# A change to a kernel

A Trainium2 kernel in Tile. Each change is traced through the code before it is run; then its result is given, and at the end why.

## The inputs

From the reference program:

~~~python
D_MODEL = 1024
BATCH = 1
SEQ = 2048
DEPTH = 1
MIX_WIDTH = D_MODEL
ATTN_HEAD_DIM = 64
ATTN_WIDTH = MIX_WIDTH // 2
ATTN_HEADS = ATTN_WIDTH // ATTN_HEAD_DIM
ATTN_KV_HEADS = ATTN_HEADS // 4
ATTN_KV_WIDTH = ATTN_KV_HEADS * ATTN_HEAD_DIM
WINDOW = 128
ATTN_BLOCK = 128
HGRN_KEY_DIM = 128
HGRN_WIDTH = MIX_WIDTH - ATTN_WIDTH
HGRN_HEADS = HGRN_WIDTH // HGRN_KEY_DIM
HGRN_VAL_DIM = HGRN_WIDTH // HGRN_HEADS
HGRN_KEY_WIDTH = HGRN_HEADS * HGRN_KEY_DIM
CHUNK = 64
IN_SPLITS = (ATTN_WIDTH, ATTN_KV_WIDTH, ATTN_KV_WIDTH, HGRN_KEY_WIDTH, HGRN_KEY_WIDTH, HGRN_WIDTH, HGRN_WIDTH)
IN_COLS = sum(IN_SPLITS)
IN_OFFSETS = tuple(int(s) for s in np.cumsum(IN_SPLITS)[:-1])
D_FF = ((8 * D_MODEL) // 3 + 255) // 256 * 256
CONV_WIDTH = 3
N_MOD = 6
EPS = 1e-6
kernel_name = "hymba_style_swa_sink_hgrn2_convffn_adaln"
_drawn_inputs = setup_inputs
def setup_inputs(seed: int = 0) -> dict:
    key = jax.random.key(seed)
    ks = jax.random.split(key, 18)
    f32 = jnp.float32
    def normal(k, shape, scale):
        return jax.random.normal(k, shape, f32) * scale
    def gain(k, shape):
        return 1.0 + 0.05 * jax.random.normal(k, shape, f32)
    return {
        "x": normal(ks[0], (BATCH, SEQ, D_MODEL), 1.0),
        "c": normal(ks[1], (BATCH, D_MODEL), 1.0),
        "ada_w": normal(ks[2], (DEPTH, D_MODEL, N_MOD * D_MODEL), 0.5 * D_MODEL ** -0.5),
        "ada_b": normal(ks[3], (DEPTH, N_MOD * D_MODEL), 0.02),
        "mix_norm_g": gain(ks[4], (DEPTH, D_MODEL)),
        "w_in": normal(ks[5], (DEPTH, D_MODEL, IN_COLS), D_MODEL ** -0.5),
        "b_in": normal(ks[6], (DEPTH, IN_COLS), 0.02),
        "attn_sinks": normal(ks[7], (DEPTH, ATTN_HEADS), 0.5),
        "attn_out_g": gain(ks[8], (DEPTH, ATTN_WIDTH)),
        "hgrn_lb_logits": normal(ks[9], (DEPTH + 1, HGRN_KEY_WIDTH), 0.5),
        "hgrn_out_g": gain(ks[10], (DEPTH, HGRN_WIDTH)),
        "w_out": normal(ks[11], (DEPTH, MIX_WIDTH, D_MODEL), MIX_WIDTH ** -0.5),
        "ffn_norm_g": gain(ks[12], (DEPTH, D_MODEL)),
        "w_up": normal(ks[13], (DEPTH, D_MODEL, 2 * D_FF), D_MODEL ** -0.5),
        "conv_w": normal(ks[14], (DEPTH, CONV_WIDTH, D_FF), CONV_WIDTH ** -0.5),
        "conv_b": normal(ks[15], (DEPTH, D_FF), 0.02),
        "w_down": normal(ks[16], (DEPTH, D_FF, D_MODEL), D_FF ** -0.5),
        "final_norm_g": gain(ks[17], (D_MODEL,)),
    }
def setup_inputs(seed=0):
    import zlib
    import numpy as np
    out = dict(_drawn_inputs(seed))
    spreads = {}
    factors = {'mix_norm_g': 4.266,
     'b_in': 4.078,
     'attn_sinks': 200.0,
     'attn_out_g': 25.741,
     'hgrn_lb_logits': 8.0,
     'hgrn_out_g': 7.74,
     'ffn_norm_g': 4.108,
     'conv_b': 26.143}
    for name, (base, spread) in spreads.items():
        noise = np.random.default_rng([zlib.crc32(name.encode()), seed]).standard_normal(out[name].shape)
        drawn = base * np.exp(spread * noise) if base else spread * noise
        out[name] = __import__('jax').numpy.asarray(drawn.astype(out[name].dtype))
    for name, factor in factors.items():
        out[name] = (out[name] * factor).astype(out[name].dtype)
    return out
~~~

## The kernel

This version passes the check below. Parts that the changes do not touch are left out, as marked.

~~~python
from contextlib import ExitStack
import concourse.bass as bass
import concourse.tile as tile
from concourse import mybir
from concourse.masks import make_identity
from concourse._compat import with_exitstack
F32 = mybir.dt.float32
F32R = mybir.dt.float32r
I32 = mybir.dt.int32
U32 = mybir.dt.uint32
AF = mybir.ActivationFunctionType
ALU = mybir.AluOpType
# ... lines 13 to 15 left out
P = 128
D = 1024
KT = D // P
T = 2048
NB = T // P
EPS = 1e-6
GT = 512
NG = T // GT
BPG = GT // P
HT = 1024
# ... lines 26 to 29 left out
def kernel_body(ctx, tc, x, c, ada_w, ada_b, mix_norm_g, w_in, b_in, attn_sinks, attn_out_g,
# ... lines 31 to 33 left out
    V, S, G, TE, SY = nc.vector, nc.scalar, nc.gpsimd, nc.tensor, nc.sync
# ... lines 35 to 37 left out
    wout_v = w_out[0].rearrange("(k p) n -> p k n", p=P)
    wup_v = w_up[0].rearrange("(k p) n -> p k n", p=P)
    wdn_v = w_down[0]
    const = ctx.enter_context(tc.tile_pool(name="const", bufs=1))
    dram = ctx.enter_context(tc.tile_pool(name="dram", bufs=1, space=DRAM))
    psp = ctx.enter_context(tc.tile_pool(name="psp", bufs=1, space=PSUM))
    mix_d = [dram.tile([P, BPG, KT, P], F32, name=f"mix_d{i}") for i in range(NG)]
    x1_d = [dram.tile([P, D], F32, name=f"x1_d{i}") for i in range(NB)]
    h2_d = [dram.tile([P, KT, HT], F32, name=f"h2_d{i}") for i in range(T // HT)]
    act_d = [[dram.tile([P, HT], F32, name=f"act_d{i}_{ff}") for ff in range(NFF)] for i in range(T // HT)]
    mod_d = dram.tile([16, P], F32, name="mod_d")
    BANKS = {"mm": 3, "hg": 2, "at": 2, "tp": 1}
    def bank(name, tag):
        return psp.tile([P, 512], F32, tag=tag, bufs=BANKS[tag], name=name)
    turn = [0]
    def spare(name, tags=("hg", "hg", "at", "at")):
        turn[0] += 1
        return bank(name, tags[turn[0] % len(tags)])
    wp = ctx.enter_context(tc.tile_pool(name="wp", bufs=3))
# ... lines 57 to 63 stand in the diff
    V.memset(ones, 1.0)
    mhalf = const.tile([P, 8], F32, name="mhalf")
    V.memset(mhalf, -0.5)
    cols = const.tile([P, 208], F32, name="cols")
    names = {}
    def load_rows(eng, dst, specs, base):
        r = 0
        for nm, src, n, view in specs:
            d = dst[r:r + n, :]
            if view is not None:
# ... lines 74 to 80 left out
    def col(nm, i=0, n=1):
# ... lines 82 to 85 left out
    def mod_piece(raw, t, ps, eng):
        if eng is TE:
            n, rhs = KT, cond
        else:
            eng.tensor_tensor(out=raw, in0=raw, in1=cond.unsqueeze(2).broadcast_to([P, KT, P]), op=ALU.mult)
            for n in (4, 2):
                eng.tensor_tensor(out=raw[:, 0:n, :], in0=raw[:, 0:n, :], in1=raw[:, n:2 * n, :], op=ALU.add)
            rhs = ones
        for k in range(n):
            TE.matmul(ps[:, 0:1], lhsT=raw[:, k, :], rhs=rhs[:, k:k + 1], start=k == 0, stop=k == n - 1)
        V.tensor_tensor(out=modc[:, t:t + 1], in0=ps[:, 0:1], in1=col("ada_b", t), op=ALU.add)
    def mod_ab(slot, gname, shift0, scale0, k0, n):
        ks_ = slice(k0, k0 + n)
        V.scalar_tensor_tensor(out=abm[:, slot, ks_], in0=modc[:, scale0 + k0:scale0 + k0 + n], scalar=1.0,
                               in1=col(gname, k0, n), op0=ALU.add, op1=ALU.mult)
        V.tensor_copy(out=abm[:, slot + 1, ks_], in_=modc[:, shift0 + k0:shift0 + k0 + n])
    def rstd_of(pool, ss, n, width, nm):
        v = pool.tile([P, n], F32, tag="rs_v", bufs=4, name=f"rv_{nm}")
        G.tensor_scalar(out=v, in0=ss, scalar1=1.0 / width, scalar2=EPS, op0=ALU.mult, op1=ALU.add)
        r = pool.tile([P, n], F32, tag="rs_r", bufs=4, name=f"rr_{nm}")
        G.tensor_tensor(out=r, in0=v, in1=mhalf[:, 0:n], op=ALU.pow)
        return r
    def split(src, hi, lo, hi_eng=None, lo_eng=None):
        if hi_eng is V:
            V.tensor_copy(out=hi, in_=src)
        else:
            S.activation(hi, src, AF.Copy)
        (lo_eng or V).tensor_tensor(out=lo, in0=src, in1=hi.bitcast(F32), op=ALU.subtract)
    def norm_rows(pool, xt, nm, tag, bufs):
        ss = pool.tile([P, 2], F32, tag="ss", bufs=4, name=f"ss_{nm}")
        for i in range(2):
            junk = pool.tile([P, 512], F32, tag=tag, bufs=bufs, name=f"junk_{nm}_{i}")
            S.activation(junk, xt[:, i * 512:(i + 1) * 512], AF.Square, accum_out=ss[:, i:i + 1])
        V.tensor_tensor(out=ss[:, 0:1], in0=ss[:, 0:1], in1=ss[:, 1:2], op=ALU.add)
        return rstd_of(pool, ss[:, 0:1], 1, D, nm)
    def modulate_k(pool, xn, slot, k, hhi, hlo, nm, tag, bufs, ps, hi_eng=None):
        for b in range(BPG):
            TE.transpose(ps[:, b * P:(b + 1) * P], xn[b][:, k * P:(k + 1) * P], ident)
        hf = pool.tile([P, GT], F32, tag=tag, bufs=bufs, name=f"hf_{nm}_{k}")
        S.activation(hf, ps, AF.Identity, scale=abm[:, slot, k:k + 1], bias=abm[:, slot + 1, k:k + 1])
        split(hf, hhi[:, k, :], hlo[:, k, :], hi_eng)
    def mm3(ps, lh, ll, rh, rl, first, last):
# ... lines 128 to 136 stand in the diff
        rA = su.tile([P, P], F32, name="rA")
        rc = su.tile([KT, P], F32, name="rc")
        SY.dma_start(out=rc, in_=rows_of(c[0]))
        nA = load_rows(S, rA, [
            ("ada_b", rows_of(ada_b[0]), 48, None),
            ("mix_g", rows_of(mix_norm_g[0]), 8, None),
            ("b_in", rows_of(b_in[0]), 22, None),
        ], 0)
        psC = bank("rowsC", "tp")
        TE.transpose(psC[:, 0:KT], rc, ident[0:KT, 0:KT])
        cond = const.tile([P, KT], F32, name="cond")
        S.activation(cond, psC[:, 0:KT], AF.Sigmoid)
        V.tensor_tensor(out=cond, in0=psC[:, 0:KT], in1=cond, op=ALU.mult)
# ... lines 150 to 156 stand in the diff
            ada0[t] = su.tile([P, KT, P], F32, tag="ada0", bufs=8, name=f"ada0_{t}")
            SY.dma_start(out=ada0[t], in_=ada_v[:, :, t * P:(t + 1) * P])
        xs += [load_x(b) for b in range(BPG)]
        load_ada0(KT)
        load_ada0(0)
        psA = bank("rowsA", "tp")
# ... lines 163 to 169 stand in the diff
                V.tensor_scalar(out=t, in0=t, scalar1=r, scalar2=None, op0=ALU.mult)
        def new_h(nm):
            return (hp_.tile([P, KT, GT], F32R, tag="hhi", name=f"hhi_{nm}"),
                    hp_.tile([P, KT, GT], F32R, tag="hlo", name=f"hlo_{nm}"))
        def load_w(c0, nm):
            r = w_raw([P, KT, P], nm)
            SY.dma_start(out=r, in_=win_v[:, :, c0:c0 + P])
            w = w_tiles([P, KT, P], nm)
            split(r, w[0], w[1])
            return w
        def load_wi(pp, nm):
            c0 = 1792 + pp * 256
            ws = []
            for q in range(2):
                r = w_raw([P, 4, 256], f"{nm}_{q}")
                SY.dma_start(out=r, in_=win_v[:, 4 * q:4 * q + 4, c0:c0 + 256])
                w = w_tiles([P, 4, 256], f"{nm}_{q}")
                split(r, w[0], w[1])
                ws.append(w)
            return ws
        def load_wq(pp, nm):
            ws = [w_tiles([P, KT, P], f"{nm}_{jj}") for jj in range(2)]
            for q in range(2):
                kq = slice(4 * q, 4 * q + 4)
                r = w_raw([P, 4, 2, P], f"{nm}_{q}")
                for kvg in range(2):
                    c0 = kvg * 256 + pp * P
                    SY.dma_start(out=r[:, :, kvg, :], in_=win_v[:, kq, c0:c0 + P])
                for jj in range(2):
                    wh, wl = (t[:, kq, :].rearrange("p k (g e) -> p k g e", g=2) for t in ws[jj])
                    split(r[:, :, :, jj * 64:(jj + 1) * 64], wh, wl)
            return ws
        units = []
        for g in range(NG):
            def add(key, fn, a):
                units.append(((g,) + key, fn, a, f"w{g}_" + "_".join(str(e) for e in key)))
# ... lines 206 to 218 left out
            for h in range(4):
                add(("hg", h), load_w, 2304 + h * P)
        index = {u[0]: n for n, u in enumerate(units)}
        loaded = []
        def weights(*key, ahead=2):
            n = index[key]
            while len(loaded) < min(n + 1 + ahead, len(units)):
                _, fn, a, nm = units[len(loaded)]
                loaded.append(fn(a, nm))
# ... lines 228 to 231 left out
        for i, c0 in enumerate(first_cols):
            r = w_raw([P, KT, P], f"w0_{i}")
            SY.dma_start(out=r, in_=win_v[:, :, c0:c0 + P])
            if i < 2:
                w = w_tiles([P, KT, P], f"w0_{i}")
            else:
                w = (su.tile([P, KT, P], F32R, name=f"w0h_{i}"), su.tile([P, KT, P], F32R, name=f"w0l_{i}"))
            split(r, w[0], w[1], lo_eng=G if i % 2 else V)
            w0.append(w)
        for b in range(BPG):
            norm_x(xs[b], b)
        hh = new_h("0")
        ps0 = [bank(f"ps0_{i}", "mm" if i < 3 else "hg") for i in range(4)]
        def first_mod(k):
            if k > 0:
                load_ada0(KT + k)
                load_ada0(k)
            mod_piece(ada0[KT + k], KT + k, bank(f"mod_ps{KT + k}", "at"), V)
# ... lines 250 to 256 stand in the diff
        for k in range(KT):
            if k + 1 < KT:
                first_h(k + 1)
            if k + 2 < KT:
                first_mod(k + 2)
            for i in range(4):
                mm3(ps0[i], w0[i][0][:, k, :], w0[i][1][:, k, :], hh[0][:, k, :], hh[1][:, k, :], k == 0, k == KT - 1)
        weights(0, "i", 0, ahead=0)
        rB = su.tile([P, P], F32, name="rB")
        nB = load_rows(SY, rB, [
# ... lines 267 to 274 left out
        psB = bank("rowsB", "tp")
        TE.transpose(psB[:, 0:nB], rB[0:nB, :], ident[0:nB, 0:nB])
        V.tensor_copy(out=cols[:, nA:nA + nB], in_=psB[:, 0:nB])
        lbt = su.tile([P, 4, 4], F32, name="lbt")
        V.tensor_tensor(out=lbt[:, 0, :], in0=col("lb", 0, 4), in1=col("lb", 4, 4), op=ALU.max)
        V.tensor_tensor(out=lbt[:, 1, :], in0=col("lb", 0, 4), in1=lbt[:, 0, :], op=ALU.subtract)
        V.tensor_tensor(out=lbt[:, 2, :], in0=col("lb", 4, 4), in1=lbt[:, 0, :], op=ALU.subtract)
        S.activation(lbt[:, 1:3, :], lbt[:, 1:3, :], AF.Exp)
        V.tensor_tensor(out=lbt[:, 2, :], in0=lbt[:, 1, :], in1=lbt[:, 2, :], op=ALU.add)
        V.reciprocal(out=lbt[:, 2, :], in_=lbt[:, 2, :])
        lbc = m1.tile([P, 4], F32, name="lbc")
        V.tensor_tensor(out=lbc, in0=lbt[:, 1, :], in1=lbt[:, 2, :], op=ALU.mult)
        omc = m1.tile([P, 4], F32, name="omc")
        V.tensor_scalar(out=omc, in0=lbc, scalar1=-1.0, scalar2=1.0, op0=ALU.mult, op1=ALU.add)
        sink = m1.tile([P, 8], F32, name="sink")
        SY.dma_start(out=sink, in_=attn_sinks[0].partition_broadcast(P))
        nsink = m1.tile([P, 8], F32, name="nsink")
        V.tensor_scalar(out=nsink, in0=sink, scalar1=-1.0, scalar2=None, op0=ALU.mult)
        bi_bc = m1.tile([P, 512], F32, name="bi_bc")
        SY.dma_start(out=bi_bc, in_=b_in[0, 1792:2304].partition_broadcast(P))
        ip = su.tile([P, P], I32, name="ip")
        G.iota(ip, pattern=[[0, P]], base=0, channel_multiplier=1)
        it = su.tile([P, P], I32, name="it")
        G.iota(it, pattern=[[1, P]], base=0, channel_multiplier=0)
        ix = su.tile([P, P], I32, name="ix")
        V.tensor_tensor(out=ix, in0=ip, in1=it, op=ALU.bitwise_xor)
        fx = su.tile([P, P], F32, name="fx")
        V.tensor_copy(out=fx, in_=ix)
        fp = su.tile([P, P], F32, name="fp")
        V.tensor_copy(out=fp, in_=ip)
        ft = su.tile([P, P], F32, name="ft")
        V.tensor_copy(out=ft, in_=it)
        mc_q = m1.tile([P, P], U32, name="mc_q")
        V.tensor_tensor(out=mc_q, in0=ft, in1=fp, op=ALU.is_le)
        mc_s = m1.tile([P, P], F32, name="mc_s")
        V.tensor_tensor(out=mc_s, in0=fp, in1=ft, op=ALU.is_le)
        mp_s = m1.tile([P, P], F32, name="mp_s")
        V.tensor_tensor(out=mp_s, in0=fp, in1=ft, op=ALU.is_gt)
        up_s = su.tile([P, P], F32, name="up_s")
# ... lines 314 to 320 stand in the diff
        def bc4(m):
# ... lines 322 to 327 stand in the diff
        def mod_end():
            for k in range(KT):
                mod_ab(2, "ffn_g", 24, 32, k, 1)
            gp = bank("gates_t", "tp")
            TE.transpose(gp[0:8, 0:P], modc[:, 16:24], ident)
            TE.transpose(gp[0:8, P:2 * P], modc[:, 40:48], ident)
            grow = m1.tile([8, 2, P], F32, name="grow")
            V.tensor_copy(out=grow, in_=gp[0:8, 0:2 * P].rearrange("p (a b) -> p a b", a=2))
            for i in range(2):
                SY.dma_start(out=mod_d[8 * i:8 * i + 8, :], in_=grow[:, i, :])
        for g in range(NG):
            hhi, hlo = hh
# ... lines 340 to 346 stand in the diff
                        mod_end()
            def proj(w, name):
                ps = bank(name, "mm")
                for k in range(KT):
                    mm3(ps, w[0][:, k, :], w[1][:, k, :], hhi[:, k, :], hlo[:, k, :], k == 0, k == KT - 1)
                return ps
            def proj_i():
                i_tok = mt.tile([P, BPG, 512], F32, tag="i_tok", bufs=1, name=f"itok_{g}")
                for pp in range(2):
                    ws = weights(g, "i", pp)
                    for bp in range(2):
                        ps = bank(f"ps_i{g}_{pp}_{bp}", "mm").rearrange("p (a b) -> p a b", a=2)
# ... lines 359 to 365 left out
                        V.tensor_tensor(out=i_tok[:, 2 * bp:2 * bp + 2, cs], in0=ps,
                                        in1=bi_bc[:, cs].unsqueeze(1).broadcast_to([P, 2, 256]), op=ALU.add)
                return i_tok
            def proj_attn():
                ps = proj(weights(g, "k", 0), f"ps_k{g}")
# ... lines 371 to 377 stand in the diff
                    TE.transpose(ps[:, b * P:(b + 1) * P], vT[:, b * P:(b + 1) * P], ident)
                v_tok = mt2.tile([P, BPG, P], F32, tag="v_tok", name=f"vtok_{g}")
                V.tensor_copy(out=v_tok, in_=ps.rearrange("p (a b) -> p a b", a=BPG))
                qT = []
                for pp in range(2):
                    ws = weights(g, "qp", pp)
                    for jj in range(2):
                        j = 2 * pp + jj
                        ps = proj(ws[jj], f"ps_q{g}_{j}")
                        t = mt2.tile([P, GT], F32, tag=f"qT{j}", bufs=1, name=f"qT_{g}_{j}")
                        S.activation(t, ps, AF.Identity, bias=col("qb", j))
                        qT.append(t)
                return qT, kT, v_tok
            def attention(qT, kT, v_tok):
                st_, cm, osbs = {}, {}, {}
                def scores(u):
                    b, kvg = divmod(u, 2)
                    gb = g * BPG + b
# ... lines 396 to 398 left out
                    comb = mt2.tile([P, 4, P], F32, tag="comb", name=f"comb_{nm}")
                    if gb == 0:
                        V.memset(comb, NEG)
                    else:
                        kp = vk_prev[1] if b == 0 else kT[:, (b - 1) * P:b * P]
                        ps = bank(f"scp_{nm}", "at")
# ... lines 405 to 407 left out
                        S.activation(comb, ps.rearrange("p (a b) -> p a b", a=4), AF.Copy)
# ... lines 409 to 419 left out
                    for j in range(4):
                        S.activation(comb[:, j, :], comb[:, j, :], AF.Exp, bias=st[:, 1, j:j + 1], scale=0.125,
                                     accum_out=st[:, 3, j:j + 1])
# ... lines 423 to 426 left out
                def values(u):
# ... lines 428 to 447 left out
                    if kvg == 0:
                        osbs[b] = mt2.tile([P, 8, 64], F32, tag="osb", name=f"osb_{gb}")
                    V.tensor_tensor(out=osbs[b][:, hs, :], in0=ops,
                                    in1=st_[u][:, 4, :].unsqueeze(2).broadcast_to([P, 4, 64]), op=ALU.mult)
                def finish(b):
                    gb = g * BPG + b
                    osf = osbs[b].rearrange("p h e -> p (h e)")
                    sqa = mt2.tile([P, 512], F32, tag="sqa", bufs=1, name=f"sqa_{gb}")
                    ss = mt2.tile([P, 1], F32, tag="ss", bufs=4, name=f"ssa_{gb}")
                    S.activation(sqa, osf, AF.Square, accum_out=ss)
                    r = rstd_of(mt2, ss, 1, 512, f"a{gb}")
                    V.tensor_scalar(out=osf, in0=osf, scalar1=r, scalar2=None, op0=ALU.mult)
                    pst = bank(f"att_t{gb}", "at")
                    for k in range(4):
                        TE.transpose(pst[:, k * P:(k + 1) * P], osf[:, k * P:(k + 1) * P], ident)
                    mo = mt2.tile([P, 4, P], F32, tag="mo", name=f"mo_{gb}")
                    V.tensor_tensor(out=mo, in0=pst.rearrange("p (a b) -> p a b", a=4),
                                    in1=col("ag", 0, 4).unsqueeze(2).broadcast_to([P, 4, P]), op=ALU.mult)
                    SY.dma_start(out=mix_d[g][:, b, 0:4, :], in_=mo)
                n = 2 * BPG
                scores(0)
                for u in range(n):
# ... lines 470 to 472 left out
                    if u % 2 == 0 and u > 0:
                        finish(u // 2 - 1)
                finish(BPG - 1)
                vk_prev[:] = [v_tok[:, BPG - 1, :], kT[:, GT - P:GT]]
            qs, ks, fs, ats, on, kts, tots = {}, {}, {}, {}, {}, {}, {}
# ... lines 478 to 484 stand in the diff
            def hg_q(h, ps):
                qs[h] = gate_mul(mt, ps, col("b_in", 6 + h), "q", 4, f"q{g}_{h}")
            def hg_f(h, ps):
                f = mt.tile([P, GT], F32, tag="f", name=f"f_{g}_{h}")
                S.activation(f, ps, AF.Sigmoid, bias=col("b_in", 10 + h))
                V.tensor_scalar(out=f, in0=f, scalar1=omc[:, h:h + 1], scalar2=lbc[:, h:h + 1], op0=ALU.mult,
                                op1=ALU.add)
                k = mt.tile([P, GT], F32, tag="K", bufs=2, name=f"K_{g}_{h}")
                V.tensor_scalar(out=k, in0=f, scalar1=-1.0, scalar2=1.0, op0=ALU.mult, op1=ALU.add)
                fs[h], ks[h] = f, k
            def hg_scores(hs_):
                for h in hs_:
                    ats[h] = mt.tile([P, 4, P], F32, tag="AT", name=f"AT_{g}_{h}")
                    tots[h] = fs[h]
                def full(h, label):
                    ps = bank(f"lv_{g}_{h}_{label}", "hg")
# ... lines 501 to 504 left out
                for h in hs_:
                    V.tensor_tensor(out=ats[h], in0=full(h, "d"), in1=bc4(ident), op=ALU.mult)
                    V.tensor_tensor(out=qs[h], in0=qs[h], in1=fs[h], op=ALU.mult)
                w = 1
                while w <= 64:
                    ns = GT // (2 * w)
# ... lines 511 to 544 left out
                    kts[h] = mt.tile([P, 4, P], F32, tag="KT", name=f"KT_{g}_{h}")
                    S.activation(kts[h], pst.rearrange("p (a b) -> p a b", a=4), AF.Copy)
            def hg_state(hs_):
# ... lines 548 to 565 left out
                for h in hs_:
# ... lines 567 to 576 left out
                    on[h] = mt2.tile([P, 4, P], F32, tag="on", bufs=4, name=f"on_{nm}")
                    S.activation(on[h], ops, AF.Square)
                    ss = mt.tile([P, 4], F32, tag="ss4", bufs=4, name=f"ssh_{nm}")
# ... lines 580 to 582 left out
            def hg_out(h, ps):
                nm = f"{g}_{h}"
                gt = gate_mul(mt2, ps, col("b_in", 18 + h), "gt", 2, f"g{nm}")
                pst = bank(f"otp_{nm}", "tp")
                for cc in range(4):
                    TE.transpose(pst[:, cc * P:(cc + 1) * P], on[h][:, cc, :], ident)
                V.scalar_tensor_tensor(out=gt, in0=pst, scalar=col("hg", h), in1=gt, op0=ALU.mult, op1=ALU.mult)
                SY.dma_start(out=mix_d[g][:, :, 4 + h, :], in_=gt.rearrange("p (b t) -> p b t", b=BPG))
            def proj_h(fn, h, nm):
                fn(h, proj(weights(g, nm, h), f"ps_{nm}{g}_{h}"))
# ... lines 593 to 601 left out
            if g + 1 < NG:
                xs = [load_x((g + 1) * BPG + b) for b in range(BPG)]
                for b in range(BPG):
                    norm_x(xs[b], (g + 1) * BPG + b)
# ... lines 606 to 608 left out
            hg_state((0, 1))
            for h in range(2, 4):
                proj_h(hg_q, h, "hq")
                after()
                proj_h(hg_f, h, "hf")
                after()
# ... lines 615 to 620 stand in the diff
            weights(g, "hg", 0)
            attention(*qkv)
# ... lines 623 to 640 stand in the diff
        return bank(name, ring[turn[0] % len(ring)])
    def w4(name, dt=F32, n=D):
# ... lines 643 to 652 stand in the diff
        return t.rearrange("p k t -> p (k t)")
    def load_gate(i):
# ... lines 655 to 668 stand in the diff
        a = w_tiles([P, KT, P], f"m{b}")
        split(r, a[0], a[1])
        xt = w4(f"x1_{b}")
        SY.dma_start(out=xt, in_=x_v[b * P:(b + 1) * P, :])
        return a, xt
    def norm_block(b, xt):
# ... lines 675 to 683 stand in the diff
            for kk in range(KH):
                k = i * KH + kk
                S.activation(hf[:, k * P:(k + 1) * P], ps[:, kk * P:(kk + 1) * P], AF.Identity,
                             scale=abm[:, 2, k:k + 1], bias=abm[:, 3, k:k + 1])
        t0 = (b % 8) * P
        SY.dma_start(out=h2_d[b // 8][:, :, t0:t0 + P], in_=hf.rearrange("p (k t) -> p k t", k=KT))
    T_OF = {"B11": 0, "B21": 1, "T2": 2, "T3": 3, "T1": 4, "T4": 5, "B22": 6}
# ... lines 691 to 697 stand in the diff
        rh = w_raw([P, 2, GT], f"th{hf_}_{k}")
        SY.dma_start(out=rh, in_=h2_d[hf_][:, KH + k, :].rearrange("p (c t) -> p c t", c=2))
        tt = s_tile(f"tt{hf_}_{k}")
        def put(key, src):
            split(src, tops[key][0][:, k, :], tops[key][1][:, k, :], lo_eng=lo_eng)
        eng.tensor_tensor(out=tt[:, 0, :], in0=rl[:, 1, :], in1=rl[:, 0, :], op=ALU.subtract)
        eng.tensor_tensor(out=tt[:, 1, :], in0=rh[:, 1, :], in1=tt[:, 0, :], op=ALU.subtract)
        if early:
            put("B11", rl[:, 0, :])
            put("B21", rh[:, 0, :])
            put("T2", tt[:, 1, :])
        if late:
            eng.tensor_tensor(out=rl[:, 1, :], in0=rh[:, 1, :], in1=rl[:, 1, :], op=ALU.subtract)
            put("T3", rl[:, 1, :])
            put("T1", tt[:, 0, :])
            eng.tensor_tensor(out=tt[:, 1, :], in0=rh[:, 0, :], in1=tt[:, 1, :], op=ALU.subtract)
            put("T4", tt[:, 1, :])
            put("B22", rh[:, 1, :])
    halo = gp_.tile([P, NFF, 2], F32, name="halo")
    V.memset(halo, 0.0)
    def prep_up(hf_, ff):
        return prep_up_sums(*prep_up_raw(hf_, ff))
    def prep_up_raw(hf_, ff):
        nm = f"{hf_}_{ff}"
        raw = []
        for which in range(2):
            r = w_raw([P, KT, P], f"wu{nm}_{which}")
            c0 = which * FF + ff * P
            SY.dma_start(out=r, in_=wup_v[:, :, c0:c0 + P])
            raw.append(r)
        ru, rv = (flat(r).rearrange("p (a n) -> p a n", a=2) for r in raw)
        wu = w_tiles([P, KT, P], f"wus{nm}")
        split(raw[0], wu[0], wu[1])
        st = s_tile(f"s{nm}")
        G.tensor_tensor(out=st[:, 0, :], in0=rv[:, 0, :], in1=rv[:, 1, :], op=ALU.add)
        G.tensor_tensor(out=rv[:, 0, :], in0=ru[:, 0, :], in1=rv[:, 0, :], op=ALU.subtract)
        G.tensor_tensor(out=st[:, 1, :], in0=st[:, 0, :], in1=ru[:, 0, :], op=ALU.subtract)
        wv = w_tiles([P, KT, P], f"wvs{nm}")
        split(raw[1], wv[0], wv[1])
        return nm, ru, st, wu, wv
    def prep_up_sums(nm, ru, st, wu, wv):
        ws = (sp.tile([P, KT, P], F32R, tag="sh", name=f"ws{nm}h"), sp.tile([P, KT, P], F32R, tag="sl", name=f"ws{nm}l"))
        split(st, flat(ws[0]).rearrange("p (a n) -> p a n", a=2), flat(ws[1]).rearrange("p (a n) -> p a n", a=2))
        G.tensor_tensor(out=st[:, 1, :], in0=ru[:, 1, :], in1=st[:, 1, :], op=ALU.subtract)
        w4_ = (sp.tile([P, KH, P], F32R, tag="s4h", name=f"w4{nm}h"), sp.tile([P, KH, P], F32R, tag="s4l", name=f"w4{nm}l"))
        split(st[:, 1, :], flat(w4_[0]), flat(w4_[1]))
        def part(w, i):
            return tuple(t[:, i * KH:(i + 1) * KH, :] for t in w)
# ... lines 746 to 749 left out
    def up(hf_, ff, ws, order):
        nm = f"{hf_}_{ff}"
        ub = w4(f"ub{nm}", n=2 + HT)
        vv = w4(f"v{nm}").rearrange("p (c t) -> p c t", c=2)
        u2 = w2(f"u2{nm}")
        uc = ub[:, 2:2 + HT].rearrange("p (c t) -> p c t", c=2)
# ... lines 756 to 761 stand in the diff
            (wh, wl), (th, tl) = ws[a], tops[b]
            ps = acc(f"ps_u{nm}_{pr}")
# ... lines 764 to 784 stand in the diff
        V.scalar_tensor_tensor(out=cc, in0=ub[:, 1:1 + HT], scalar=col("cw", NFF + ff), in1=cc, op0=ALU.mult,
                               op1=ALU.add)
        V.scalar_tensor_tensor(out=cc, in0=ub[:, 0:HT], scalar=col("cw", ff), in1=cc, op0=ALU.mult, op1=ALU.add)
        S.activation(cc, cc, AF.Silu)
        V.tensor_tensor(out=cc, in0=cc, in1=vv.rearrange("p c t -> p (c t)"), op=ALU.mult)
        SY.dma_start(out=act_d[hf_][ff], in_=cc)
    def prep_down(hf_, ch, ff, acts):
        nm = f"{hf_}_{ch}_{ff}"
        r = w_raw([P, D], f"wd{nm}")
        SY.dma_start(out=r, in_=wdn_v[ff * P:(ff + 1) * P, :])
        w = w_tiles([P, D], f"wds{nm}")
        if ff % 2 == 0:
            ra = w4(f"ar{nm}").rearrange("p (i t) -> p i t", i=2)
            for i in range(2):
                SY.dma_start(out=ra[:, i, :], in_=act_d[hf_][ff + i][:, ch * GT:(ch + 1) * GT])
            ah = w4(f"ah{nm}", F32R).rearrange("p (i t) -> p i t", i=2)
            al = w4(f"al{nm}", F32R).rearrange("p (i t) -> p i t", i=2)
            split(ra, ah, al)
            acts[:] = [ah, al]
        split(r, w[0], w[1])
        return w, (acts[0][:, ff % 2, :], acts[1][:, ff % 2, :])
    def down_mm(ps, unit, b4, first, last):
        (wh, wl), (ah, al) = unit
        bs = slice(b4 * P, (b4 + 1) * P)
        for nh in range(2):
# ... lines 810 to 830 stand in the diff
    pend = None
    for b in range(NB):
        if b + 2 < NB:
            mixes.append(load_mix(b + 2))
        (ah, al), xt = mixes[b]
        for nh in range(2):
            ps = acc(f"ps_o{b}_{nh}")
            for k in range(KT):
                wh, wl = (t[:, k % KH, :] for t in wo[nh][k // KH])
                mm3(ps, ah[:, k, :], al[:, k, :], wh, wl, k == 0, k == KT - 1)
# ... lines 841 to 863 stand in the diff
            if ff + 1 < NFF:
                ups = prep_up(hf_, ff + 1)
# ... lines 866 to 872 stand in the diff
            ps = []
            for b4 in range(BPG):
                ps.append([acc(f"ps_d{hf_}{ch}{b4}{nh}") if b4 * 2 + nh < 7 else bank(f"ps_d{hf_}{ch}{b4}{nh}", "tp")
                           for nh in range(2)])
            tail = 2
            for ff in range(NFF):
                if ff < NFF - tail:
                    for b4 in range(BPG):
                        down_mm(ps, units[ff], b4, ff == 0, False)
                if nxt < len(todo):
# ... lines 883 to 885 left out
                    u = prep_down(hf_, c_, f_, acts)
                    (units if c_ == ch else units_n).append(u)
                    nxt += 1
                elif hf_ == 0 and ff == NFF - 1:
                    ups = prep_up_raw(1, 0)
                if hf_ == 0 and ch == 1 and ff in (2, 6, 10, 14):
                    if ff == 2:
                        new_t(1, tuple(T_OF))
                    build_t(1, (ff - 2) // 4, True, True)
            b0 = hf_ * 8 + ch * BPG
            x2s = [load_x2(b0), load_x2(b0 + 1)]
            for b4 in range(BPG):
                for ff in range(NFF - tail, NFF):
                    down_mm(ps, units[ff], b4, False, ff == NFF - 1)
                finish(hf_, b0 + b4, ps[b4], x2s[b4])
                if b4 + 2 < BPG:
                    x2s.append(load_x2(b0 + b4 + 2))
            if ch == 0:
                units = units_n
            elif hf_ == 0:
                ups = prep_up_sums(*ups)
_INS = ['x', 'c', 'ada_w', 'ada_b', 'mix_norm_g', 'w_in', 'b_in', 'attn_sinks', 'attn_out_g', 'hgrn_lb_logits',
        'hgrn_out_g', 'w_out', 'ffn_norm_g', 'w_up', 'conv_w', 'conv_b', 'w_down', 'final_norm_g']
_OUTS = [((1, T, D), 'float32')]
def kernel(**inputs):
# ... lines 911 to 917 left out
    for name in _INS:
        a = _np.ascontiguousarray(inputs[name])
        arrays[f"in_{name}_dram"] = a
        args.append(nc.dram_tensor(f"in_{name}_dram", a.shape, _mybir.dt.from_np(a.dtype), kind="ExternalInput").ap())
    for i, (shape, dtype) in enumerate(_OUTS):
        dt = _mybir.dt.from_np(_np.dtype(dtype))
        args.append(nc.dram_tensor(f"out_{i}_dram", shape, dt, kind="ExternalOutput").ap())
# ... lines 925 to 929 left out
~~~

## The check

Each version is built for the chip and then run in the instruction-level simulator with its race detector on. The run must end, and the outputs must be finite and agree with the reference within bounds. A version can fail by a data race, a semaphore race, a deadlock, NaN or inf, wrong values, a read of memory that it has not written, or a refusal by the build. The simulator fills memory that was never written with NaN and refuses most reads of bytes that still belong to an earlier tile. Tile gives a tile its slot at its first write; tiles of one tag take their slots in the order in which the code first writes them, while other ready work may be reordered; a deadlock over slots is found when the kernel is built.

## Change 1, to the kernel above

~~~diff
--- before.py
+++ after.py
@@ -57,7 +57,7 @@
     def w_tiles(shape, nm):
         return (wp.tile(shape, F32R, tag="whi", name=f"{nm}h"), wp.tile(shape, F32R, tag="wlo", name=f"{nm}l"))
     def w_raw(shape, nm):
-        return wp.tile(shape, F32, tag="wraw", name=f"{nm}r")
+        return wp.tile(shape, F32, tag="wraw", bufs=4, name=f"{nm}r")
     ident = const.tile([P, P], F32, name="ident")
     make_identity(nc, ident)
     ones = const.tile([P, 2], F32, name="ones")
@@ -128,9 +128,20 @@
         TE.matmul(ps, lhsT=lh, rhs=rh, start=first, stop=False)
         TE.matmul(ps, lhsT=lh, rhs=rl, start=False, stop=False)
         TE.matmul(ps, lhsT=ll, rhs=rh, start=False, stop=last)
+    KH = KT // 2
+    def t_block(pool, i, nm):
+        return (pool.tile([P, KH, GT], F32R, tag=f"T{i}h", name=f"{nm}h"),
+                pool.tile([P, KH, GT], F32R, tag=f"T{i}l", name=f"{nm}l"))
+    def load_wout(pool, nh, kh):
+        w = t_block(pool, 3 + 2 * nh + kh, f"wo{nh}{kh}")
+        for q in range(2):
+            k0 = kh * KH + 2 * q
+            r = w_raw([P, 2, 512], f"wor{nh}{kh}{q}")
+            SY.dma_start(out=r, in_=wout_v[:, k0:k0 + 2, nh * 512:(nh + 1) * 512])
+            split(r, w[0][:, 2 * q:2 * q + 2, :], w[1][:, 2 * q:2 * q + 2, :], lo_eng=G if q else V)
+        return w
     with ExitStack() as mx:
         hp_ = mx.enter_context(tc.tile_pool(name="hp", bufs=1))
-        mt = mx.enter_context(tc.tile_pool(name="mt", bufs=2))
         m1 = mx.enter_context(tc.tile_pool(name="m1", bufs=1))
         setup = ExitStack()
         su = setup.enter_context(tc.tile_pool(name="su", bufs=1))
@@ -150,7 +161,7 @@
         xs = []
         ada0 = {}
         def load_x(b):
-            t = mt.tile([P, D], F32, tag="x", bufs=4, name=f"x_{b}")
+            t = (su if b < BPG else mt).tile([P, D], F32, tag="x", bufs=4, name=f"x_{b}")
             SY.dma_start(out=t, in_=x_v[b * P:(b + 1) * P, :])
             return t
         def load_ada0(t):
@@ -163,7 +174,7 @@
         TE.transpose(psA[:, 0:nA], rA[0:nA, :], ident[0:nA, 0:nA])
         V.tensor_copy(out=cols[:, 0:nA], in_=psA[:, 0:nA])
         def norm_x(t, b):
-            r = norm_rows(mt, t, f"x{b}", "ln", 3)
+            r = norm_rows(su if b < BPG else mt, t, f"x{b}", "ln", 3)
             if b < BPG:
                 S.activation(t, t, AF.Copy, scale=r)
             else:
@@ -250,7 +261,7 @@
             mod_piece(ada0[k], k, bank(f"mod_ps{k}", "at"), TE if k < 2 else G)
             mod_ab(0, "mix_g", 0, KT, k, 1)
         def first_h(k):
-            modulate_k(mt, xs, 0, k, hh[0], hh[1], "h0", "ln", 3, bank(f"tp0_{k}", "tp"))
+            modulate_k(su, xs, 0, k, hh[0], hh[1], "h0", "ln", 3, bank(f"tp0_{k}", "tp"))
         first_mod(0)
         first_h(0)
         first_mod(1)
@@ -314,7 +325,7 @@
         V.tensor_tensor(out=up_s, in0=ft, in1=fp, op=ALU.is_gt)
         lev = {}
         for h in (1, 2, 4, 8, 16):
-            t1 = su.tile([P, P], F32, name=f"lvt{h}")
+            t1 = su.tile([P, P], F32, tag="lvt", name=f"lvt{h}")
             V.scalar_tensor_tensor(out=t1, in0=fx, scalar=float(h), in1=up_s, op0=ALU.is_ge, op1=ALU.mult)
             lev[h] = m1.tile([P, P], U32, name=f"lev{h}")
             V.scalar_tensor_tensor(out=lev[h], in0=fx, scalar=float(2 * h), in1=t1, op0=ALU.is_lt, op1=ALU.mult)
@@ -322,6 +333,8 @@
             return m.unsqueeze(1).broadcast_to([P, 4, P])
         setup.close()
         mt2 = mx.enter_context(tc.tile_pool(name="mt2", bufs=2, reuse_waits="tile"))
+        hgp = ExitStack()
+        mt = hgp.enter_context(tc.tile_pool(name="mt", bufs=2, side="right", reuse_waits="tile"))
         scar = {}
         vk_prev = [None, None]
         defer = list(range(16, 48))
@@ -340,7 +353,7 @@
             def after():
                 if defer:
                     t = defer.pop(0)
-                    raw = mt2.tile([P, KT, P], F32, tag="ada", bufs=1, name=f"ada_{t}")
+                    raw = mt.tile([P, KT, P], F32, tag="ada", bufs=1, name=f"ada_{t}")
                     SY.dma_start(out=raw, in_=ada_v[:, :, t * P:(t + 1) * P])
                     mod_piece(raw, t, bank(f"mod_ps{t}", "tp"), V)
                     if not defer:
@@ -371,7 +384,7 @@
                 kT = mt2.tile([P, GT], F32, tag="kT", name=f"kT_{g}")
                 S.activation(kT, ps, AF.Identity, bias=col("b_in", 4))
                 ps = proj(weights(g, "v", 0), f"ps_v{g}")
-                vT = mt.tile([P, GT], F32, tag="vT", bufs=1, name=f"vT_{g}")
+                vT = mt2.tile([P, GT], F32, tag="vT", bufs=1, name=f"vT_{g}")
                 S.activation(vT, ps, AF.Identity, bias=col("b_in", 5))
                 ps = bank(f"vtp_{g}", "tp")
                 for b in range(BPG):
@@ -478,7 +491,7 @@
             def gate_mul(pool, ps, bcol, tag, bufs, nm):
                 a = pool.tile([P, GT], F32, tag=tag, bufs=bufs, name=f"a_{nm}")
                 S.activation(a, ps, AF.Identity, bias=bcol)
-                sg = mt.tile([P, GT], F32, tag="sg", bufs=2, name=f"s_{nm}")
+                sg = mt2.tile([P, GT], F32, tag="sg", bufs=2, name=f"s_{nm}")
                 S.activation(sg, ps, AF.Sigmoid, bias=bcol)
                 G.tensor_tensor(out=a, in0=a, in1=sg, op=ALU.mult)
                 return a
@@ -615,6 +628,9 @@
             weights(g, "k", 0)
             hg_scores((2, 3))
             hg_state((2, 3))
+            if g + 1 == NG:
+                hgp.close()
+                tb = ctx.enter_context(tc.tile_pool(name="tb", bufs=1, side="right", reuse_waits="tile"))
             after()
             qkv = proj_attn()
             after()
@@ -623,18 +639,18 @@
             for h in range(4):
                 proj_h(hg_out, h, "hg")
                 after()
+                if g + 1 == NG and h == 1:
+                    wo = [[load_wout(tb, nh, kh) for kh in range(2)] for nh in range(2)]
             if g + 1 < NG:
                 hh = new_h(f"{g + 1}")
                 for k in range(KT):
                     modulate_k(mt, xs, 0, k, hh[0], hh[1], f"h{g + 1}", "ln", 3, bank(f"tp{g + 1}_{k}", "tp"), V)
         assert not defer
     ta = ctx.enter_context(tc.tile_pool(name="ta", bufs=1, reuse_waits="tile"))
-    tb = ctx.enter_context(tc.tile_pool(name="tb", bufs=1, reuse_waits="tile"))
     sp = ctx.enter_context(tc.tile_pool(name="sp", bufs=1, reuse_waits="tile"))
     gp_ = ctx.enter_context(tc.tile_pool(name="gp", bufs=1, reuse_waits="tile"))
     wk = ctx.enter_context(tc.tile_pool(name="wk", bufs=1, reuse_waits="tile"))
     mod_f = mod_d.rearrange("r e -> (r e)")
-    KH = KT // 2
     ring = ("mm", "hg", "at", "mm", "hg", "at", "mm")
     def acc(name):
         turn[0] += 1
@@ -643,10 +659,6 @@
         return wk.tile([P, n], dt, tag="w4", bufs=6, name=name)
     def w2(name):
         return wk.tile([P, GT], F32, tag="w2", bufs=2, name=name)
-    def t_block(i, nm):
-        pool = ta if i < 3 else tb
-        return (pool.tile([P, KH, GT], F32R, tag=f"T{i}h", name=f"{nm}h"),
-                pool.tile([P, KH, GT], F32R, tag=f"T{i}l", name=f"{nm}l"))
     def s_tile(nm):
         return sp.tile([P, 2, KH * P], F32, tag="s", name=nm)
     def flat(t):
@@ -655,14 +667,6 @@
         t = gp_.tile([P, D], F32, tag="gate", name=f"gate{i}")
         SY.dma_start(out=t, in_=mod_f[i * D:(i + 1) * D].partition_broadcast(P))
         return t
-    def load_wout(nh, kh):
-        w = t_block(3 + 2 * nh + kh, f"wo{nh}{kh}")
-        for q in range(2):
-            k0 = kh * KH + 2 * q
-            r = w_raw([P, 2, 512], f"wor{nh}{kh}{q}")
-            SY.dma_start(out=r, in_=wout_v[:, k0:k0 + 2, nh * 512:(nh + 1) * 512])
-            split(r, w[0][:, 2 * q:2 * q + 2, :], w[1][:, 2 * q:2 * q + 2, :], lo_eng=G if q else V)
-        return w
     def load_mix(b):
         r = w_raw([P, KT, P], f"mr{b}")
         SY.dma_start(out=r, in_=mix_d[b // BPG][:, b % BPG, :, :])
@@ -675,9 +679,11 @@
         r = norm_rows(wk, xt, f"f{b}", "w2", 2)
         xn = w4(f"xn{b}")
         V.tensor_scalar(out=xn, in0=xt, scalar1=r, scalar2=None, op0=ALU.mult)
+        return b, xn
+    def turn_block(b, xn):
         hf = w4(f"hf{b}")
         for i in range(2):
-            ps = bank(f"tpg{b}_{i}", "tp")
+            ps = acc(f"tpg{b}_{i}")
             for kk in range(KH):
                 k = i * KH + kk
                 TE.transpose(ps[:, kk * P:(kk + 1) * P], xn[:, k * P:(k + 1) * P], ident)
@@ -691,7 +697,8 @@
     tops = {}
     def new_t(hf_, keys):
         for key in keys:
-            tops[key] = t_block(T_OF[key], f"t{hf_}_{key}")
+            i = T_OF[key]
+            tops[key] = t_block(ta if i < 3 else tb, i, f"t{hf_}_{key}")
     def build_t(hf_, k, early, late, eng=G, lo_eng=V):
         rl = w_raw([P, 2, GT], f"tl{hf_}_{k}")
         SY.dma_start(out=rl, in_=h2_d[hf_][:, k, :].rearrange("p (c t) -> p c t", c=2))
@@ -756,6 +763,14 @@
         V.tensor_copy(out=ub[:, 0:2], in_=halo[:, ff, :])
         def add(dst, ps, other):
             V.tensor_tensor(out=dst, in0=ps, in1=other, op=ALU.add)
+        sums = [("s1", (1,), lambda d: S.activation(u2, d[1], AF.Copy)),
+                ("c11", ("s1", 2), lambda d: add(uc[:, 0, :], d[2], u2)),
+                ("u2", ("c11", 6), lambda d: add(u2, d[6], u2)),
+                ("u3", ("u2", 7), lambda d: add(vv[:, 0, :], d[7], u2)),
+                ("c22", ("u3", 5), lambda d: add(vv[:, 1, :], d[5], vv[:, 0, :])),
+                ("u4", ("u3", 5), lambda d: add(u2, d[5], u2)),
+                ("c21", ("c22", 4), lambda d: add(vv[:, 0, :], d[4], vv[:, 0, :])),
+                ("c12", ("u4", 3), lambda d: add(uc[:, 1, :], d[3], u2))]
         done = {}
         for pr in order:
             a, b = PRODUCTS[pr]
@@ -764,21 +779,10 @@
             for k in range(KH):
                 mm3(ps, wh[:, k, :], wl[:, k, :], th[:, k, :], tl[:, k, :], k == 0, k == KH - 1)
             done[pr] = ps
-            if pr == 1:
-                S.activation(u2, ps, AF.Copy)
-            elif pr == 2:
-                add(uc[:, 0, :], ps, u2)
-            elif pr == 3:
-                add(uc[:, 1, :], ps, u2)
-            elif pr == 4:
-                add(vv[:, 0, :], ps, vv[:, 0, :])
-            elif pr == 5:
-                add(vv[:, 1, :], ps, vv[:, 0, :])
-                add(u2, ps, u2)
-            if pr in (2, 6) and 2 in done and 6 in done:
-                add(u2, done[6], u2)
-            if pr in (2, 6, 7) and 2 in done and 6 in done and 7 in done:
-                add(vv[:, 0, :], done[7], u2)
+            for key, needs, fn in sums:
+                if key not in done and all(n in done for n in needs):
+                    fn(done)
+                    done[key] = True
         V.tensor_copy(out=halo[:, ff, :], in_=ub[:, HT:HT + 2])
         cc = w4(f"cc{nm}")
         S.activation(cc, ub[:, 2:2 + HT], AF.Identity, scale=col("cw", 2 * NFF + ff), bias=col("cb", ff))
@@ -810,21 +814,27 @@
             ns = slice(nh * 512, (nh + 1) * 512)
             mm3(ps[b4][nh], ah[:, bs], al[:, bs], wh[:, ns], wl[:, ns], first, last)
     def finish(hf_, b, ps, x2):
+        ts = []
+        for nh in range(2):
+            ts.append(w2(f"t{b}_{nh}"))
+            V.tensor_tensor(out=ts[nh], in0=ps[nh], in1=gate[:, nh * 512:(nh + 1) * 512], op=ALU.mult)
         for nh in range(2):
             ns = slice(nh * 512, (nh + 1) * 512)
-            t = w2(f"t{b}_{nh}")
-            V.tensor_tensor(out=t, in0=ps[nh], in1=gate[:, ns], op=ALU.mult)
-            V.tensor_tensor(out=x2[:, ns], in0=t, in1=x2[:, ns], op=ALU.add)
-        r = norm_rows(wk, x2, f"o{b}", "w2", 2)
+            V.tensor_tensor(out=x2[:, ns], in0=ts[nh], in1=x2[:, ns], op=ALU.add)
+        ss = wk.tile([P, 1], F32, tag="ss1", bufs=4, name=f"sso{b}")
+        S.activation(s_tile(f"junk{b}"), x2.rearrange("p (a n) -> p a n", a=2), AF.Square, accum_out=ss)
+        r = rstd_of(wk, ss, 1, D, f"o{b}")
         V.scalar_tensor_tensor(out=x2, in0=x2, scalar=r, in1=fin_g, op0=ALU.mult, op1=ALU.mult)
         SY.dma_start(out=out_v[b * P:(b + 1) * P, :], in_=x2)
     def load_x2(b):
-        t = sp.tile([P, D], F32, tag=("sh", "sl")[b % 2], name=f"x2_{b}")
+        if b % BPG < 2:
+            t = sp.tile([P, D], F32, tag=("sh", "sl")[b % 2], name=f"x2_{b}")
+        else:
+            t = w4(f"x2_{b}")
         SY.dma_start(out=t, in_=x1_d[b])
         return t
     mixes = [load_mix(0)]
     gate = load_gate(0)
-    wo = [[load_wout(nh, kh) for kh in range(2)] for nh in range(2)]
     mixes.append(load_mix(1))
     fin_g = gp_.tile([P, D], F32, name="fin_g")
     SY.dma_start(out=fin_g, in_=final_norm_g.partition_broadcast(P))
@@ -841,23 +851,22 @@
             ns = slice(nh * 512, (nh + 1) * 512)
             t = w2(f"ot{b}_{nh}")
             V.tensor_tensor(out=t, in0=ps, in1=gate[:, ns], op=ALU.mult)
-            G.tensor_tensor(out=xt[:, ns], in0=t, in1=xt[:, ns], op=ALU.add)
+            V.tensor_tensor(out=xt[:, ns], in0=t, in1=xt[:, ns], op=ALU.add)
         SY.dma_start(out=x1_d[b], in_=xt)
-        if pend is not None:
-            norm_block(*pend)
-        pend = (b, xt)
+        prev, pend = pend, norm_block(b, xt)
+        if prev is not None:
+            turn_block(*prev)
         if b == 9:
             new_t(0, ("B11", "B21", "T2"))
         if 10 <= b < 14:
             build_t(0, b - 10, True, False)
-    norm_block(*pend)
     new_t(0, ("T3", "T1", "T4", "B22"))
     ups = prep_up(0, 0)
     for k in range(KH):
         build_t(0, k, False, True)
     gate = load_gate(1)
-    order0 = (1, 6, 2, 7, 5, 4, 3)
-    order1 = (1, 7, 2, 6, 5, 4, 3)
+    order = (1, 7, 2, 6, 5, 4, 3)
+    orders = {(0, 0): (1, 6, 2, 7, 5, 4, 3), (1, 0): (1, 7, 2, 4, 6, 5, 3)}
     for hf_ in range(T // HT):
         for ff in range(NFF):
             cur = ups
@@ -866,7 +875,9 @@
             else:
                 acts = []
                 units = [prep_down(hf_, 0, f, acts) for f in range(2)]
-            up(hf_, ff, cur, order0 if ff == 0 and hf_ == 0 else order1)
+            up(hf_, ff, cur, orders.get((hf_, ff), order))
+            if hf_ == 0 and ff == 0:
+                turn_block(*pend)
         todo = [(ch, ff) for ch in range(2) for ff in range(NFF)]
         nxt = 2
         for ch in range(2):
~~~

### Trace

1. Hunks in order.
- `w_raw` gains `bufs=4` on tag `wraw` in `wp`.
- `KH`, `t_block(pool, i, nm)` and `load_wout(pool, …)` move ahead of the mixer; the left-hand pool `mt` goes away there.
- `load_x`, `norm_x` and `first_h` use `su` for the first four blocks.
- The `lvt` tiles share one tag in `su`.
- `mt` is created after `setup.close()` on the right side, under `hgp`.
- `ada` moves to `mt`; `vT` and `sg` move to `mt2`.
- At the last group `hgp.close()` runs, then `tb` opens on the right; `wo` is loaded after h == 1.
- `norm_block` splits into `norm_block` and `turn_block`, whose PSUM comes from `acc`.
- `up` gets a `sums` table.
- `finish` is rewritten: two `w2` tiles, a junk tile from `s_tile`, `ss1` tiles.
- `load_x2` uses `sh`/`sl` for two blocks and `w4` for the other two.
- The residual add moves from G to V; new orders; the last `turn_block` runs after `up(0,0)`.

2. `wraw` at four slots adds one 4 KiB slot per partition. The pool totals cannot be formed, since the mixer tiles are partly left out.

3. Is `mt` used before it exists or after it closes? Before it exists, blocks 0 to 3 take `su` by `b < BPG`, and `first_h` takes `su`. After `hgp.close()` in g = 3, `proj_attn` takes `mt2`, and so does `gate_mul` for both `gt` and `sg`. `after()` would touch `mt` only while `defer` is non-empty. It has 32 entries. The printed calls per group are 4 (h = 2, 3), at least 2 around attention, and 4 in the hg loop, so 30 over three groups, plus 4 in g = 3 before the close. That is 34, so the list is empty by then. Lines left out in `attention` cannot be judged.

4. `lvt` with one slot: each `t1` is written, then read by the next instruction, which writes `lev[h]`. The next `t1` waits for that read, and nothing keeps an older one. Closed.

5. `load_wout(tb, …)` needs `wout_v`, `KH` and `t_block`, all defined earlier. Tags T3 to T6 are later rewritten by `new_t(0, ("T3","T1","T4","B22"))`, after the last `wo` matmul in code. Closed.

6. `w4` with six slots in the out-projection. At trip b = 3 the live tiles are xt3, xt4 and xn2 (awaiting `turn_block(2)`). Then xt5, xn3 and hf2 are first written, making six; xn1 and hf1 finish with earlier work. At b = 15, xn15 stays live across `up(0,0)`, which adds ub, v and cc, then hf15: five. This closes on the count of six.

7. Does the late `turn_block` for block 15 feed anything too late? It writes `h2_d[1]`. The reads of `h2_d[1]` are in `build_t(1, …)`, at ch == 1 of half 0, much later. `build_t(0, …)` starts at b = 10, and block 7 was turned at b = 8. Closed.

8. `sums`, by order (1,7,2,6,5,4,3): 1 gives s1; 7 nothing; 2 gives c11; 6 gives u2 then u3; 5 gives c22 and u4; 4 gives c21; 3 gives c12. The values are u2 = P1, c11 = P2+P1, u2 += P6, vv0 = P7+u2, vv1 = P5+vv0, u2 += P5, vv0 += P4, uc1 = P3+u2. These are the old formulas. For (1,7,2,4,6,5,3), P4 waits until c22 has read vv0, by `("c22", 4)`. For (1,6,2,7,5,4,3), c11 and u2 both follow 2, in list order. The ring offers seven accumulators as 3 mm, 2 hg, 2 at, so held products fit. Each add has one PSUM input, which the Trainium skill's PSUM page permits for VectorE. No fault here.

9. `finish`, shapes and engine: `s_tile` is `[P, 2, 512]` F32, x2 viewed as `[P, 2, 512]`, and `accum_out=ss` is `[P, 1]`. ScalarE reads and writes SBUF. Legal.

10. But what holds the slot of tag `s`? `sp` is `bufs=1`, and `s_tile` passes no `bufs`, so tag `s` has one slot. Its users are `tt` in `build_t`, `st` in `prep_up_raw`, and now `junk{b}`. NFF = 2816 / 128 = 22, and `todo` has 44 entries. In half 0, `nxt` starts at 2; ch 0 raises it to 24 over 22 trips, and ch 1 raises it to 44 over ff = 0..19. At ff = 20 the `elif` is false, since 20 is not 21. At ff = 21 `nxt < len(todo)` is false and `ff == NFF - 1` holds, so `ups = prep_up_raw(1, 0)` runs. It writes `st` through `G.tensor_tensor(out=st[:, 0, :], …)` and returns it.

11. Who frees that `st`? Its last reads are in `prep_up_sums`: `split(st, …)`, the G subtraction, and `split(st[:, 1, :], …)`. That call stands at the end, `elif hf_ == 0: ups = prep_up_sums(*ups)`, after all four `finish` calls of ch 1. In code order the first `finish` is block 4, writing `s_tile("junk4")`. So junk4's first write needs st(1,0) released.

12. Can `prep_up_sums` run ahead of `finish(4)`, since other ready work may be reordered? Its first split writes `ws` into tags `sh` and `sl`, one slot each. Before it in code, `x2s = [load_x2(b0), load_x2(b0 + 1)]` with b0 = 4: 4 % 4 = 0 and 5 % 4 = 1, so x2_4 takes `sh` and x2_5 takes `sl`. First writes within a tag keep code order, so ws(1,0) must follow x2_4 in `sh`. x2_4 is released only after `out_v` is stored, and the store follows the scaling by `r`, which follows `ss`, which the activation into junk4 produces.

13. The cycle: junk4 waits for st(1,0); st(1,0) is released after the splits into `ws`; `ws` waits for x2_4's `sh` slot; x2_4 is released after the scaling and store that need junk4's activation. No side has a second slot. The earlier version put junk in `w2`, so this edge did not exist. In ch 0 the same junk is harmless: the last `s` user was `st` of an earlier unit or a finished `tt`, with all reads before it in code.

14. Remaining: `w4` in `load_x2` for b % 4 of 2 and 3 adds two tiles next to `ar`, `ah`, `al`; these can be released by the down matmuls. The two `w2` tiles for `ts` fit two slots. Neither changes the finding.

15. Weighing: a space refusal cannot be formed from the printed lines, and no race or value error was found. The slot cycle in steps 10 to 13 rests on one-slot tags and code order and holds on every schedule. The forecast is that the build finds a deadlock over the slot of tag `s` at the end of half 0's second chunk.

Verdict before the run: it deadlocks (chance of passing: 4 in 100).

### Result

The version deadlocked.

~~~text
DeadlockException: Deadlock detected!
Tile ws1_0h_14851 (needed by I-14853, InstActivation from kernel.py::112) is waiting for a slot of tag 'sh' of pool 'sp' (bufs=1); all of that tag's slots are held by x2_4_14735.
Tile junk4_14758 (needed by I-14759, InstActivation from kernel.py::825) is waiting for a slot of tag 's' of pool 'sp' (bufs=1); all of that tag's slots are held by s1_0_14727.
Tile wu1_2_1r_14998 (needed by I-14999, InstDMACopy from kernel.py::733) is waiting for a slot of tag 'wraw' of pool 'wp' (bufs=4); all of that tag's slots are held by wu1_0_0r_14719, wu1_1_0r_14860, wu1_1_1r_14862, wu1_2_0r_14996.
If the tiles on a line above must be live at the same time, raise bufs= for their tag or give some of them another tag.
  line 936, in kernel: with _tile.TileContext(nc) as tc:
~~~

## Why change 1 failed

Another version passed the same check. Against the failing version:

~~~diff
--- before.py
+++ after.py
@@ -813,7 +813,7 @@
         for nh in range(2):
             ns = slice(nh * 512, (nh + 1) * 512)
             mm3(ps[b4][nh], ah[:, bs], al[:, bs], wh[:, ns], wl[:, ns], first, last)
-    def finish(hf_, b, ps, x2):
+    def finish(b, ps, x2, before_up):
         ts = []
         for nh in range(2):
             ts.append(w2(f"t{b}_{nh}"))
@@ -822,12 +822,13 @@
             ns = slice(nh * 512, (nh + 1) * 512)
             V.tensor_tensor(out=x2[:, ns], in0=ts[nh], in1=x2[:, ns], op=ALU.add)
         ss = wk.tile([P, 1], F32, tag="ss1", bufs=4, name=f"sso{b}")
-        S.activation(s_tile(f"junk{b}"), x2.rearrange("p (a n) -> p a n", a=2), AF.Square, accum_out=ss)
+        junk = w4(f"junk{b}") if before_up else s_tile(f"junk{b}").rearrange("p a n -> p (a n)")
+        S.activation(junk, x2, AF.Square, accum_out=ss)
         r = rstd_of(wk, ss, 1, D, f"o{b}")
         V.scalar_tensor_tensor(out=x2, in0=x2, scalar=r, in1=fin_g, op0=ALU.mult, op1=ALU.mult)
         SY.dma_start(out=out_v[b * P:(b + 1) * P, :], in_=x2)
-    def load_x2(b):
-        if b % BPG < 2:
+    def load_x2(b, before_up):
+        if b % BPG < 2 or not before_up:
             t = sp.tile([P, D], F32, tag=("sh", "sl")[b % 2], name=f"x2_{b}")
         else:
             t = w4(f"x2_{b}")
@@ -863,7 +864,7 @@
     new_t(0, ("T3", "T1", "T4", "B22"))
     ups = prep_up(0, 0)
     for k in range(KH):
-        build_t(0, k, False, True)
+        build_t(0, k, False, True, V)
     gate = load_gate(1)
     order = (1, 7, 2, 6, 5, 4, 3)
     orders = {(0, 0): (1, 6, 2, 7, 5, 4, 3), (1, 0): (1, 7, 2, 4, 6, 5, 3)}
@@ -904,13 +905,14 @@
                         new_t(1, tuple(T_OF))
                     build_t(1, (ff - 2) // 4, True, True)
             b0 = hf_ * 8 + ch * BPG
-            x2s = [load_x2(b0), load_x2(b0 + 1)]
+            before_up = hf_ == 0 and ch == 1
+            x2s = [load_x2(b0 + i, before_up) for i in range(2)]
             for b4 in range(BPG):
                 for ff in range(NFF - tail, NFF):
                     down_mm(ps, units[ff], b4, False, ff == NFF - 1)
-                finish(hf_, b0 + b4, ps[b4], x2s[b4])
+                finish(b0 + b4, ps[b4], x2s[b4], before_up)
                 if b4 + 2 < BPG:
-                    x2s.append(load_x2(b0 + b4 + 2))
+                    x2s.append(load_x2(b0 + b4 + 2, before_up))
             if ch == 0:
                 units = units_n
             elif hf_ == 0:
~~~

The message prints both halves of the cycle: `junk4` waits for the slot of tag `s`, held by `s1_0`, and `ws1_0h` waits for the slot of tag `sh`, held by `x2_4`. Each of these tags has `bufs=1`.

At `ff == NFF - 1` in half 0, chunk 1, `ups = prep_up_raw(1, 0)` writes `st` (named `s1_0`). Its last readers are in `prep_up_sums`, called only after the four `finish` calls. The first of these is block 4, whose `S.activation(s_tile(f"junk{b}"), …)` needs the slot of `s`. Until it runs there is no `ss`, so no scaling by `r` and no store of `x2_4`, which `load_x2` put in `sh` (4 % 2 = 0). The split in `prep_up_sums` that would begin to free `s1_0` needs that `sh` slot. The `wraw` line is likely a consequence: `ru` and the units behind it wait for the same sums.

The deciding rule: a one-slot tag passes on only when its holder's last use is over, here a read for both `s1_0` and `x2_4`.

In the passing kernel `x2` also used `sh` and `sl`, but the junk came from `w2` through `norm_rows`, so no edge to `s` existed.

The repair's `junk = w4(f"junk{b}") if before_up else …`, with `before_up = hf_ == 0 and ch == 1`, removes that edge in the one chunk where `st` is pending. This cures the cycle.

On a chip. The build stops while the instructions are being ordered, so no program exists and nothing reaches a chip.

The trace in hindsight. The forecast was right. Steps 10 to 13 decided it, and step 13's cycle is the one printed: `junk4` behind `s1_0`, and `ws1_0h` behind `x2_4`. The recount holds: `todo` has 44 entries, `nxt` goes from 2 to 24 and then reaches 44 at ff = 19, so the `elif` fires at ff = 21, and block 4 takes `sh`. 

Step 10 takes `NFF` as 22 from the reference's `D_FF` and passes over left-out lines in the `nxt` loop; the message confirms that `s1_0` was live. Step 3 leaves the left-out lines of `attention` open, and step 2 leaves the space total unformed. The failing build ran nothing, so it does not settle the values checked in step 8; the version that passed leaves `sums` and the orders unchanged, and its values agreed.

To carry over. When scratch is moved onto a one-slot tag, check whether a tile of that tag is written before the code and read only after it, and whether that later reader needs a slot which the code itself must first release.
